# A change to a kernel

A Trainium2 kernel in Tile for eight cores. Each change is traced through the code before it is run; then its result is given, and at the end why.

## The inputs

From the reference program:

~~~python
D_MODEL = 1024
BATCH = 1
SEQ = 512
DEPTH = 1
HEAD_DIM = 64
NSA_HEADS = D_MODEL // (2 * HEAD_DIM)
NSA_KV_GROUPS = max(1, NSA_HEADS // 4)
NSA_HPG = NSA_HEADS // NSA_KV_GROUPS
NSA_CMP_LEN = 32
NSA_CMP_STRIDE = 16
NSA_CMP_HID = 128
NSA_SEL_BLOCK = 64
NSA_SEL_TOP = 16
NSA_WINDOW = 512
NSA_Q_CHUNK = 64
MOBA_HEADS = D_MODEL // (2 * HEAD_DIM)
MOBA_BLOCK = 256
MOBA_TOP = 3
MOBA_Q_CHUNK = 32
N_EXPERTS = 32
TOP_K = 4
D_FF = 1024
SWIGLU_LIMIT = 7.0
SWIGLU_ALPHA = 1.702
MOE_BLOCK = 128
EPS = 1e-6
NEG = -1e30
FORCE_SCORE = 1e4
NSA_W = NSA_HEADS * HEAD_DIM
NSA_KV_W = NSA_KV_GROUPS * HEAD_DIM
MOBA_W = MOBA_HEADS * HEAD_DIM
MIX_W = NSA_W + MOBA_W
IN_WIDTHS = (NSA_W, NSA_KV_W, NSA_KV_W, NSA_KV_W, NSA_KV_W, NSA_KV_W, NSA_KV_W,
             3 * NSA_HEADS, MOBA_W, MOBA_W, MOBA_W)
IN_W = sum(IN_WIDTHS)
kernel_name = 'hybrid_nsa_moba_moe_block'
_gather_blocks = jax.vmap(jax.vmap(lambda blocks, idx: blocks[idx]))
_drawn_inputs = setup_float32
def setup_float32(seed: int = 0) -> dict:
    key = jax.random.key(0)
    ks = jax.random.split(key, 21)
    n = jax.random.normal
    f32 = jnp.float32
    D = D_MODEL
    return {
        'x': n(ks[0], (BATCH, SEQ, D), f32),
        'c': n(ks[1], (BATCH, D), f32),
        'ada_w': n(ks[2], (DEPTH, D, 6 * D), f32) * (0.5 * D ** -0.5),
        'ada_b': n(ks[3], (DEPTH, 6 * D), f32) * 0.01,
        'ln1_g': 1.0 + 0.01 * n(ks[4], (DEPTH, D), f32),
        'ln2_g': 1.0 + 0.01 * n(ks[5], (DEPTH, D), f32),
        'w_in': n(ks[6], (DEPTH, D, IN_W), f32) * D ** -0.5,
        'nsa_q_gain': 1.0 + 0.01 * n(ks[7], (DEPTH, HEAD_DIM), f32),
        'nsa_k_gain': 1.0 + 0.01 * n(ks[8], (DEPTH, HEAD_DIM), f32),
        'nsa_cmp_pos': 0.1 * n(ks[9], (DEPTH, 2, NSA_CMP_LEN, HEAD_DIM), f32),
        'nsa_cmp_w1': n(ks[10], (DEPTH, 2, NSA_CMP_LEN * HEAD_DIM, NSA_CMP_HID), f32) * (NSA_CMP_LEN * HEAD_DIM) ** -0.5,
        'nsa_cmp_w2': n(ks[11], (DEPTH, 2, NSA_CMP_HID, HEAD_DIM), f32) * NSA_CMP_HID ** -0.5,
        'moba_q_gain': 1.0 + 0.01 * n(ks[12], (DEPTH, HEAD_DIM), f32),
        'moba_k_gain': 1.0 + 0.01 * n(ks[13], (DEPTH, HEAD_DIM), f32),
        'w_out': n(ks[14], (DEPTH, MIX_W, D), f32) * MIX_W ** -0.5,
        'router_w': n(ks[15], (DEPTH, D, N_EXPERTS), f32) * D ** -0.5,
        'router_b': 0.01 * n(ks[16], (DEPTH, N_EXPERTS), f32),
        'exp_w1': n(ks[17], (DEPTH, N_EXPERTS, D, 2 * D_FF), f32) * D ** -0.5,
        'exp_b1': 0.01 * n(ks[18], (DEPTH, N_EXPERTS, 2 * D_FF), f32),
        'exp_w2': n(ks[19], (DEPTH, N_EXPERTS, D_FF, D), f32) * D_FF ** -0.5,
        'exp_b2': 0.01 * n(ks[20], (DEPTH, N_EXPERTS, D), f32),
    }
def setup_float32(seed=0):
    import zlib
    import numpy as np
    out = dict(_drawn_inputs(seed))
    spreads = {}
    factors = {'ada_b': 3.58,
     'ln1_g': 8.0,
     'ln2_g': 4.694,
     'nsa_q_gain': 8.0,
     'nsa_k_gain': 8.0,
     'nsa_cmp_pos': 4.675,
     'moba_q_gain': 8.0,
     'moba_k_gain': 8.0,
     'router_b': 4.72,
     'exp_b1': 24.57,
     'exp_b2': 64.0}
    for name, (base, spread) in spreads.items():
        noise = np.random.default_rng([zlib.crc32(name.encode()), seed]).standard_normal(out[name].shape)
        drawn = base * np.exp(spread * noise) if base else spread * noise
        out[name] = jnp.asarray(drawn.astype(out[name].dtype))
    for name, factor in factors.items():
        out[name] = (out[name] * factor).astype(out[name].dtype)
    return out
def setup_inputs():
    return {k: jnp.asarray(v).astype(jnp.bfloat16) for k, v in setup_float32(0).items()}
~~~

## The kernel

This version passes the check below. Parts that the changes do not touch are left out, as marked.

~~~python
import numpy as np
import ml_dtypes
from contextlib import ExitStack
from concourse import bass, mybir
BF = mybir.dt.bfloat16
F32 = mybir.dt.float32
FH = mybir.dt.float16
I32 = mybir.dt.int32
ACT = mybir.ActivationFunctionType
ALU = mybir.AluOpType
AX = mybir.AxisListType
DEP = mybir.DependencyInfo(mybir.DependencyClass.Sync, mybir.DependencyReason.DATA)
GROUP = [list(range(8))]
ALL8 = ("core_a", "core_b", "hbm")
S, D, DFF, NE, EPC = 512, 1024, 1024, 32, 4
NEG = -30000.0
CAP = 128
C_ID, C_MQ, C_TRI, C_IOTA, C_CMQ, C_SEL16, C_SEL = 0, 128, 256, 384, 512, 636, 652
C_N = 908
KA = 3 * 512 + 31
WC = 579
def input_shard_spec():
    return {
        "exp_w1": (None, ALL8, None, None),
        "exp_b1": (None, ALL8, None),
        "exp_w2": (None, ALL8, None, None),
    }
# ... lines 28 to 62 left out
class Arena:
    def __init__(self, pool, start, size):
        self.pool, self.at, self.end = pool, start, start + size
    def tile(self, shape, dt, name):
        n = mybir.dt.size(dt)
        for s in shape[1:]:
            n *= s
        n = (n + 31) // 32 * 32
        assert self.at + n <= self.end, (name, self.at, n, self.end)
        t = self.pool.tile(shape, dt, name=name, offset=self.at)
        self.at += n
        return t
def kernel(tc, ins, outs):
# ... lines 76 to 81 left out
    pid = nc.sync.partition_id()
    pidg = nc.gpsimd.partition_id()
    KB = 1024
    E0 = 24 * KB
    W0 = 80 * KB
    NS = 6
    X0 = 176 * KB
    with ExitStack() as es:
        M = es.enter_context(tc.sbuf_pool(name="M", bufs=1))
        PS = es.enter_context(tc.psum_pool(name="PS", bufs=8))
        nb = [0]
        def bank(shape, dt=F32, name="bk"):
            nb[0] += 1
            return PS.tile(shape, dt, name=f"{name}{nb[0]}", tag="b")
        R0 = Arena(M, 0, E0)
        E = Arena(M, E0, W0 - E0)
        def slot_arena(i, n=1):
            return Arena(M, W0 + 16 * KB * i, 16 * KB * n)
        ident_t = R0.tile([128, 128], BF, "ident_t")
        C = R0.tile([128, C_N], BF, "C")
        ones = R0.tile([128, 128], BF, "ones")
        blk = R0.tile([128, 128], BF, "blk")
        identh = R0.tile([128, 128], FH, "identh")
        identf = R0.tile([128, 128], F32, "identf")
        epsn = {n: R0.tile([128, 1], F32, f"eps{n}") for n in (D, 64)}
        one1 = R0.tile([1, 1], FH, "one1")
        x2p = R0.tile([64, D], F32, "x2p")
        x2T = R0.tile([128, 8, 64], FH, "x2T")
        g2b = R0.tile([128, D], FH, "g2b")
        gown = R0.tile([64, NE + 1], FH, "gown")
        gn_ = R0.tile([64, NE], FH, "gn_")
        rg = R0.tile([128, 4], F32, "rg")
        GoT = R0.tile([NE, 64], FH, "GoT")
        b2s = R0.tile([NE, D], BF, "b2s")
        mod2 = R0.tile([128, 8, 4], FH, "mod2")
        m2r = R0.tile([32, 128], FH, "m2r")
        h2all = [R0.tile([128, 4, D // 2], FH, f"h2all{j}") for j in range(2)]
        gall = R0.tile([128, 4, NE + 1], FH, "gall")
        ge = R0.tile([128, 4, EPC], F32, "ge")
        mk = R0.tile([128, 4, EPC], BF, "mk")
        slot = R0.tile([128, 4, EPC], F32, "slot")
        cnti = R0.tile([1, EPC], I32, "cnti")
        ident = ident_t[:]
        EL = Arena(M, X0, 16 * KB)
        PR = EL.tile([128, 4, D], FH, "PR")
        ada1 = EL.tile([128, 8, 256], BF, "ada1")
        wo = EL.tile([128, D], BF, "wo")
        xown = EL.tile([64, D], BF, "xown")
        win = E.tile([128, 8, WC], BF, "win")
        hT = E.tile([128, 8, S], FH, "hT")
        xt = E.tile([128, 4, D], BF, "xt")
        cw1 = [E.tile([128, 8, 128], BF, f"cw1{c}") for c in range(2)]
        wog = E.tile([128, D], FH, "wog")
        c8 = E.tile([8, 128], BF, "c8")
        cw2 = E.tile([128, 2, 64], BF, "cw2")
        gn = E.tile([3, 128], BF, "gn")
        lng = E.tile([16, 128], BF, "lng")
        posr = E.tile([8, 128], BF, "posr")
        adab = E.tile([1, 768], BF, "adab")
        rw = E.tile([128, 8, NE], BF, "rw")
        rb = E.tile([1, NE], BF, "rb")
        b1r = R0.tile([128, 128], BF, "b1r")
        rwf = E.tile([128, 8, NE], F32, "rwf")
        qTT = E.tile([68, 2 * S], FH, "qTT")
        kTT = E.tile([68, KA], FH, "kTT")
        V = E.tile([128, 4, 195], FH, "V")
        one128 = E.tile([128, 1], F32, "one128")
        gates = E.tile([128, 4, 3], F32, "gates")
        pha = E.tile([128, 8, 64], FH, "pha")
        kcS = E.tile([128, S], FH, "kcS")
        cT = E.tile([128, 8], FH, "cT")
        cf = E.tile([128, 8], F32, "cf")
        ce = E.tile([128, 8], F32, "ce")
        mine1 = E.tile([128, 2], FH, "mine1")
        mine2 = E.tile([128, 4], FH, "mine2")
        mod1 = E.tile([128, 8, 2], FH, "mod1")
        ss = E.tile([128, 4], F32, "ss")
        rs = E.tile([128, 4], F32, "rs")
        lnT = E.tile([128, 16], F32, "lnT")
        gnT = E.tile([128, 3], F32, "gnT")
        posT = E.tile([128, 8], FH, "posT")
        aT = E.tile([128, 8], F32, "aT")
        bT = E.tile([128, 8], F32, "bT")
        A2T = E.tile([128, 8], F32, "A2T")
        cst = E.tile([64, NE], F32, "cst")
        sh2b = E.tile([64, D], FH, "sh2b")
        sh2T = E.tile([128, 8], F32, "sh2T")
# ... lines 169 to 173 left out
        def load(dst, src, depth=4, **kw):
            ins_ = nc.sync.dma_start(dst, src, **kw)
            if len(big) >= depth:
                tc.add_manual_dep(ins_.ins, big[-depth].ins.name, DEP, reason="shallow queue")
            big.append(ins_)
        nc.sync.dma_start(c8[:], ins["c"].rearrange("o (k p) -> (o k) p", p=128))
        nc.scalar.dma_start(ident_t[:], cin[:, C_ID:C_ID + 128])
        nc.scalar.dma_start(lng[0:8, :], ins["ln1_g"].rearrange("o (k p) -> (o k) p", p=128))
        nc.scalar.dma_start(lng[8:16, :], ins["ln2_g"].rearrange("o (k p) -> (o k) p", p=128))
        av = ins["ada_w"].rearrange("l (k p) c -> (l p) k c", p=128)
        for k in range(0, 8, 4):
            load(ada1[:, k:k + 4, :], av[:, k:k + 4, bass.ds(pid * 256, 256)])
        nc.gpsimd.dma_start(adab[:, 0:256], ins["ada_b"][:, bass.ds(pidg * 256, 256)])
        nc.gpsimd.dma_start(adab[:, 256:768], ins["ada_b"][:, bass.ds(pidg * 512 + 2048, 512)])
        xv = ins["x"].rearrange("b (i p) d -> (b p) i d", p=128)
        for i in range(4):
            load(xt[:, i, :], xv[:, i, :])
        load(C[:], cin[:, :])
        wv = ins["w_in"].rearrange("l (k p) c -> (l p) k c", p=128)
        cols = [(0, h * 64, 64), (64, h * 64 + 1304, 64), (256, g * 64 + dh * 32 + 512, 32), (288, g * 64 + dh * 32 + 640, 32),
                (320, h * 64 + 1816, 64), (128, g * 64 + 768, 64), (192, g * 64 + 1024, 64), (384, g * 64 + 896, 64), (448, g * 64 + 1152, 64),
                (512, h * 64 + 2328, 64), (576, h * 3 + 1280, 3)]
        def load_cw1():
            for c in range(2):
                cv_ = ins["nsa_cmp_w1"][0, c].rearrange("(h j q e d) n -> q h e d j n", h=2, j=8, q=2, e=2)
                for q in range(2):
                    r = 64 * q + 32 * c
                    load(cw1[c][r:r + 32, :, :], cv_[q, bass.ds(lh, 1), bass.ds(dh, 1)].rearrange("h e d j n -> (h e d) j n"))
        for n_, (dst, src, n) in enumerate(cols):
            if n_ == 5:
                load_cw1()
            load(win[:, :, dst:dst + n], wv[:, :, bass.ds(src, n)], allow_slow_non_contiguous=True)
        pieces = []
        def load_piece():
            n = len(pieces)
            e, part = divmod(n, 3)
            t = [Arena(M, W0 + 8 * KB * ((2 * n + b) % (2 * NS)), 8 * KB).tile([128, 8, 512], BF, f"w{n}_{b}") for b in range(2)]
            w1 = ins["exp_w1"][0, e].rearrange("(k p) f -> p k f", p=128)
            w2 = ins["exp_w2"][0, e].rearrange("(k p) f -> p k f", p=128)
            src = (w1[:, :, 0:1024], w1[:, :, 1024:2048], w2)[part]
            for b in range(2):
                if n == 11:
                    for j in range(2):
                        for q in range(2):
                            load(t[b][:, 4 * q:4 * q + 4, 256 * j:256 * j + 256], src[:, 4 * q:4 * q + 4, 512 * b + 256 * j:512 * b + 256 * j + 256])
                else:
                    for q in range(4):
                        load(t[b][:, 2 * q:2 * q + 2, :], src[:, 2 * q:2 * q + 2, 512 * b:512 * b + 512], depth=3 if 3 <= n < NS else 4)
            pieces.append(t)
        late = {}
        def late_loads():
            ada2 = late["ada2"] = Arena(M, E0 + 9280 + 8 * KB, 8 * KB).tile([128, 8, 512], BF, "ada2")
            for k in range(0, 8, 2):
                load(ada2[:, k:k + 2, :], av[:, k:k + 2, bass.ds(pid * 512 + 2048, 512)])
            wov = ins["w_out"].rearrange("l (s q p) c -> (l s) q p c", s=2, p=64)
            for s in range(2):
                load(wo[64 * s:64 * s + 64, :], wov[s, bass.ds(pid, 1)].rearrange("q p c -> (q p) c"))
            for _ in range(NS):
                load_piece()
        MAN = {mybir.EngineType.PE, mybir.EngineType.Activation, mybir.EngineType.DVE, mybir.EngineType.Pool}
# ... lines 234 to 238 left out
        s_h2 = cc.sems[5:]
        nc.scalar.preload_act_table_set("natural_log_exp_and_others")
        nc.vector.memset(ones[:], 1.0)
        for n in (D, 64):
            nc.vector.memset(epsn[n][:], n * 1e-6)
        nc.vector.memset(blk[:], 0.0)
        nc.vector.memset(blk[0:64, 0:64], 1.0)
        nc.vector.memset(blk[64:128, 64:128], 1.0)
        nc.vector.memset(one1[:], 1.0)
        nc.vector.memset(b1r[:], 0.0)
        for c in range(2):
            for q in range(2):
                r = 64 * q + 32 * (1 - c)
                nc.gpsimd.memset(cw1[c][r:r + 32, :, :], 0.0)
        nc.vector.memset(one128[:], 1.0)
        for r, c, nme in ((0, 0, "nsa_q_gain"), (0, 64, "moba_q_gain"), (1, 0, "nsa_k_gain"), (1, 64, "nsa_k_gain"),
                          (2, 0, "moba_k_gain"), (2, 64, "moba_k_gain")):
            nc.gpsimd.dma_start(gn[r:r + 1, c:c + 64], ins[nme][:, :])
        ea2 = ea + 2 * KB
        assert ea2 + 7 * KB <= W0, ea2
        wt = ones[:].unsqueeze(1).to_broadcast([128, 4, 128])
        pw = bank([128, S], name="pw")
        def warm(n):
            for _ in range(n):
                nc.tensor.matmul(pw[:].rearrange("p (a b) -> p a b", a=4), ones[:], wt, start=True, stop=True)
        def rsq(dst, src, n, p=128):
            nc.scalar.activation(dst, src, ACT.Ln, bias=epsn[n][0:p])
            nc.scalar.activation(dst, dst, ACT.Exp, scale=-0.5)
        warm(6)
        pt = bank([128, 8], BF)
        nc.tensor.transpose(pt[:], c8[:], ident[0:8, 0:8])
        nc.vector.tensor_copy(identh[:], ident)
        nc.vector.tensor_copy(cf[:], pt[:])
        nc.vector.tensor_scalar(ce[:], cf[:], -1.0, 80.0, ALU.mult, ALU.min)
        nc.scalar.activation(ce[:], ce[:], ACT.Exp)
        nc.vector.tensor_scalar_add(ce[:], ce[:], 1.0)
        nc.vector.reciprocal(ce[:], ce[:])
        nc.vector.tensor_mul(cT[:], cf[:], ce[:])
        def mod_part(w, off, mine, mod, n, sem):
            pm = bank([128, n])
            for c in range(n):
                for k in range(8):
                    nc.tensor.matmul(pm[:, c:c + 1], w[:, k, 128 * c:128 * c + 128], cT[:, k:k + 1], start=k == 0, stop=False)
                nc.tensor.matmul(pm[:, c:c + 1], adab[0:1, off + 128 * c:off + 128 * c + 128], one1[:], start=False, stop=True)
            nc.vector.tensor_copy(mine[:], pm[:])
            return cc.remote_dma_broadcast_einops(mod[:], mine[:], remote_sem=sem, repeat="R p c -> S p R c")
        warm(2)
        inc_mod1 = mod_part(ada1, 0, mine1, mod1, 2, s_mod1)
        warm(6)
        for c in range(2):
            pv_ = ins["nsa_cmp_pos"][0, c].rearrange("(h j q) d -> q h j d", h=2, q=2)
            for q in range(2):
                r = 64 * q + 32 * c
                nc.gpsimd.dma_start(posr[:, r:r + 32], pv_[q, bass.ds(lhg, 1), :, bass.ds(dhg * 32, 32)].rearrange("h j d -> (h j) d"))
        cc.wait_inc(s_mod1, inc_mod1, acquire=[mod1[:]])
        junk = [hT[:, 2 * b:2 * b + 2, :].rearrange("p a s -> p (a s)") for b in range(2)]
        for i in (0, 2):
            nc.scalar.activation(junk[0], xt[:, i, :], ACT.Square, accum_out=ss[:, i:i + 1])
            nc.vector.scalar_tensor_tensor(junk[1], xt[:, i + 1, :], 1.0, xt[:, i + 1, :], ALU.mult, ALU.mult, accum_out=ss[:, i + 1:i + 2])
        pt = bank([128, 16], BF)
        nc.tensor.transpose(pt[:], lng[:], ident[0:16, 0:16])
        nc.vector.tensor_copy(lnT[:], pt[:])
        m1 = mod1[:].rearrange("p r c -> p (r c)")
# ... lines 302 to 305 left out
        dx = [Arena(M, ea2 + KB * 5 + 256 * i, 256).tile([128, 128], FH, f"dx{i}") for i in range(4)]
        for i in range(4):
            nc.vector.tensor_scalar(dx[i][:], identh[:], rs[:, i:i + 1], 32.0, ALU.mult, ALU.mult)
        def ln1_chunk(k):
            ptx = bank([128, S], name="ptx")
            for i in range(4):
                nc.tensor.matmul(ptx[:, 128 * i:128 * i + 128], xt[:, i, 128 * k:128 * k + 128], dx[i][:], start=True, stop=True)
            if k % 2:
                nc.scalar.activation(hT[:, k, :], ptx[:], ACT.Identity, bias=bT[:, k:k + 1], scale=aT[:, k:k + 1])
            else:
                nc.vector.tensor_scalar(hT[:, k, :], ptx[:], aT[:, k:k + 1], bT[:, k:k + 1], ALU.mult, ALU.add)
# ... lines 317 to 321 left out
        W = 495
# ... lines 323 to 325 left out
        class Normed:
            def __init__(self, n, cols, outs_, gi):
                self.outs, self.gi, self.rows, self.cols = outs_, gi, 64 * len(outs_), cols
                self.pz = bank([self.rows, S], name="pz")
                ar = Arena(M, ea2 + 3 * KB * (n % 2), 3 * KB)
                self.sq = ar.tile([self.rows, S], BF, f"sq{n}")
                self.rr = ar.tile([self.rows, S], F32, f"rr{n}")
            def mm(self, k0, k1):
                for k in range(k0, k1):
                    nc.tensor.matmul(self.pz[:], win[:, k, self.cols:self.cols + self.rows], hT[:, k, :], start=k == 0, stop=k == 7)
            def square(self):
                nc.scalar.activation(self.sq[:], self.pz[:], ACT.Square)
            def root(self):
                rows = self.rows
                pss = bank([rows, S], name="pss")
                nc.tensor.matmul(pss[:], blk[0:rows, 0:rows], self.sq[:], start=True, stop=True)
                rsq(self.rr[:], pss[:], 64, rows)
            def scale(self, *bs):
                for b in bs:
                    dst = self.outs[b]
                    r = slice(64 * b, 64 * b + 64)
                    nc.vector.scalar_tensor_tensor(dst[0:64, :], self.pz[r, :], gnT[r, self.gi:self.gi + 1], self.rr[r, :], ALU.mult, ALU.mult)
# ... lines 348 to 378 left out
        def vproj(i):
            pB = bank([128, 195], name="pB")
            for k in range(8):
                nc.tensor.matmul(pB[:], hT[:, k, 128 * i:128 * i + 128], win[:, k, 384:579], start=k == 0, stop=k == 7)
            nc.scalar.copy(V[:, i, :], pB[:])
# ... lines 384 to 390 left out
        CA = Arena(M, ea2 + 6 * KB, W0 - ea2 - 6 * KB)
        phs = CA.tile([128, 64], FH, "phs")
# ... lines 393 to 398 left out
        def spread(off, j):
            pb = bank([128, 512], name="pb")
            for k in range(4):
                r = off + 4 * j + k
                nc.tensor.matmul(pb[:, 128 * k:128 * k + 128], identh[0:32, r:r + 1].to_broadcast([32, 128]), m2r[:], start=True, stop=True)
            return slice(512 * j, 512 * j + 512), pb
        AT = Arena(M, ea, 2 * KB)
        oT = AT.tile([128, 4, 128], FH, "oT")
        st = AT.tile([128, 4, 16], F32, "st")
        sd = AT.tile([128, 4, 31], F32, "sd")
        PTR = [ea2 + 4 * KB, ea2 + 5 * KB, E0, E0 + KB]
        Pp = Arena(M, E0 + 9280, 8 * KB).tile([128, 4, D], FH, "Pp")
        vcA = CA.tile([31, 64], FH, "vcA")
        hx = R0.tile([128, 64], F32, "hx")
        gx = R0.tile([128, 2, 31], F32, "gx")
        gu = R0.tile([128, 2, 31], F32, "gu")
        hid = CA.tile([128, 2, 31], FH, "hid")
        kcq = R0.tile([31, 64], F32, "kcq")
        kss = CA.tile([31, 1], F32, "kss")
        kcn = CA.tile([31, 64], FH, "kcn")
        att = ((qT[1], kT[2], 2), (qT[0], kT[0], 0), (qT[0], kT[1], 1))
        items = [(3, 0), (2, 0), (1, 0), (0, 0), (3, 1), (3, 2), (2, 1), (2, 2), None, (1, 1), (1, 2), (0, 1), (0, 2)]
        N = len(items)
# ... lines 422 to 437 left out
        def stage_max(n):
            ps = pss_[n]
            if items[n] is None:
                nc.vector.tensor_reduce(st[:, :, 3], ps[:], AX.X, ALU.max)
                nc.vector.tensor_scalar_max(st[:, :, 3], st[:, :, 3], -20000.0)
                nc.vector.tensor_tensor(sd[:], ps[:], st[:, :, 3:4].to_broadcast([128, 4, 31]), ALU.subtract)
            else:
                i, a = items[n]
                nc.vector.tensor_reduce(st[:, i, a:a + 1], ps[:], AX.X, ALU.max, negate=True)
        def stage_exp(n):
            ar = Arena(M, ea2 + KB * (n % 4), KB)
            ps = pss_.pop(n)
            if items[n] is None:
                P = ar.tile([128, 4, 31], FH, f"P{n}")
                nc.scalar.activation(P[:], sd[:], ACT.Exp)
            else:
                i, a = items[n]
                P = ar.tile([128, 128 * (i + 1)], FH, f"P{n}")
                nc.scalar.activation(P[:], ps[:], ACT.Exp, bias=st[:, i, a:a + 1], accum_out=st[:, i, 4 + a:5 + a])
            Ps[n] = P
        def stage_rc(n):
            if items[n] is None:
                nc.vector.tensor_reduce(st[:, :, 7], Ps[n][:], AX.X, ALU.add)
                nc.vector.tensor_scalar_max(st[:, :, 7], st[:, :, 7], 1e-20)
                nc.vector.reciprocal(st[:, :, 11], st[:, :, 7])
                nc.vector.tensor_mul(st[:, :, 11], st[:, :, 11], gates[:, :, 0])
            else:
                i, a = items[n]
                nc.vector.reciprocal(st[:, i, 8 + a:9 + a], st[:, i, 4 + a:5 + a])
        def stage_norm(n):
            P = Ps[n]
            if items[n] is None:
                nc.vector.tensor_mul(P[:], P[:], st[:, :, 11:12].to_broadcast([128, 4, 31]))
            else:
                i, a = items[n]
                rc = st[:, i, 8 + a:9 + a]
                if a:
                    nc.vector.tensor_scalar(P[:], P[:], rc, gates[:, i, a:a + 1], ALU.mult, ALU.mult)
                else:
                    nc.vector.tensor_scalar_mul(P[:], P[:], rc)
        def stage_t(n):
            P = Ps.pop(n)
            rows, w = (31, 512) if items[n] is None else (128, 128 * (items[n][0] + 1))
            ptp = pts_[n] = bank([rows, w], FH, "ptp")
            for j in range(w // 128):
                src = P[:, j, :] if items[n] is None else P[:, 128 * j:128 * j + 128]
                nc.tensor.transpose(ptp[:, 128 * j:128 * j + 128], src, identh[:])
        def stage_copy(n):
            ptp = pts_.pop(n)
            PT = PTs[n] = Arena(M, PTR[n % 4], KB).tile(list(ptp.shape), FH, f"PT{n}")
            if n in DVE_COPY:
                nc.vector.tensor_copy(PT[:], ptp[:])
            else:
                nc.scalar.copy(PT[:], ptp[:])
        def first(rows):
            r = rows not in begun
            begun.add(rows)
            return r
        def stage_pv(n):
            PT = PTs.pop(n)
            if items[n] is None:
                nc.tensor.matmul(poT[0:64, :, :].rearrange("p i t -> p (i t)"), vcA[:], PT[:], start=first(0), stop=True, skip_group_check=True)
                return
            i, a = items[n]
            r = 0 if a else 64
            for j in range(i + 1):
                nc.tensor.matmul(poT[r:r + 64, i, :], V[:, j, 64 * att[a][2]:64 * att[a][2] + 64], PT[:, 128 * j:128 * j + 128], start=first(r), stop=j == i, skip_group_check=True)
        def fin_a(i):
            nc.vector.tensor_copy(oT[:, i, :], poT[:, i, :])
        def fin_b(i):
            for j in range(2):
                sl = slice(512 * j, 512 * j + 512)
                pp = bank([128, 512], name="pp")
                nc.tensor.matmul(pp[:], oT[:, i, :], wog[:, sl], start=True, stop=True)
                if j or i >= 2:
                    nc.scalar.copy(Pp[:, i, sl], pp[:])
                else:
                    nc.vector.tensor_copy(Pp[:, i, sl], pp[:])
            o_sent.append(cc.remote_dma_broadcast_einops(PR[:, i, :], Pp[:, i, :], remote_sem=s_pr, rearrange="R (S t) c -> S (R t) c"))
        def cmp0():
            cc.wait_inc(s_pha, inc_pha, acquire=[pha[:]])
            pg4 = pha[:, bass.ds(pidg // 4 * 4, 4), :]
            for d in range(3):
                nc.gpsimd.tensor_add(hx[:], pg4[:, d + 1, :], pg4[:, 0, :] if d == 0 else hx[:])
            for c in range(2):
                nc.gpsimd.tensor_scalar(gx[:, c, :], hx[:, 32 * c:32 * c + 31], hx[:, 32 * c + 31:32 * c + 32], None, ALU.add)
            nc.gpsimd.tensor_mul(gu[:], gx[:], gx[:])
            nc.gpsimd.tensor_scalar(gu[:], gu[:], 0.044715, 1.0, ALU.mult, ALU.add)
            nc.gpsimd.tensor_mul(gu[:], gu[:], gx[:])
            nc.gpsimd.tensor_scalar(gu[:], gu[:], -2.0 * 0.7978845608028654, 43.0, ALU.mult, ALU.min)
            nc.gpsimd.dma_start(rw[:], ins["router_w"].rearrange("l (k p) e -> (l p) k e", p=128))
            nc.gpsimd.dma_start(rb[:], ins["router_b"][:, :])
        def cmp1():
            nc.scalar.activation(gu[:], gu[:], ACT.Exp)
            nc.scalar.activation(gu[:], gu[:], ACT.Ln, bias=one128[:])
            nc.scalar.activation(gu[:], gu[:], ACT.Exp, scale=-1.0)
            nc.gpsimd.tensor_mul(hid[:], gu[:], gx[:])
        def cmp2():
            pk = pos_["pk"] = bank([31, 2, 64], name="pk")
            for c in range(2):
                nc.tensor.matmul(pk[:, c, :], hid[:, c, :], cw2[:, c, :], start=True, stop=True)
            nc.scalar.activation(kcq[:], pk[:, 0, :], ACT.Square, accum_out=kss[:])
            rsq(kss[:], kss[:], 64, 31)
            nc.vector.tensor_copy(vcA[:], pk[:, 1, :])
        def cmp3():
            pk = pos_["pk"]
            nc.vector.tensor_scalar_mul(kcn[:], pk[:, 0, :], kss[:])
        def cmp4():
            pkt = bank([64, 31], FH, "pkt")
            nc.tensor.transpose(pkt[:], kcn[:], identh[0:31, 0:31])
            nc.vector.tensor_scalar_mul(kTc[0:64, :], pkt[:], gnT[0:64, 1:2])
        def mod_a():
            cc.wait_inc(s_mod2, pos_["m2"], acquire=[mod2[:]])
            pm2 = bank([32, 128], FH, "pm2")
            nc.tensor.transpose(pm2[:], m2, identh[:])
            nc.vector.tensor_copy(m2r[:], pm2[:])
            nc.gpsimd.tensor_scalar(A2T[:], m2[:, 16:24], 1.0, 32.0, ALU.add, ALU.mult)
            nc.gpsimd.tensor_mul(A2T[:], A2T[:], lnT[:, 8:16])
            nc.gpsimd.tensor_copy(sh2T[:], m2[:, 8:16])
        def mod_b(j):
            sl, pb = spread(0, j)
            nc.vector.tensor_mul(wog[:, sl], pb[:], wo[:, sl])
        def mod_c():
            nc.gpsimd.tensor_copy(rwf[:], rw[:])
            for i in range(4):
                nc.gpsimd.dma_start(xown[16 * i:16 * i + 16, :], ins["x"][0, bass.ds(pidg * 16 + 128 * i, 16), :])
            nc.gpsimd.dma_start(b1r[0:64, :], ins["exp_b1"].rearrange("l e (c p) -> (l e c) p", p=128))
            nc.gpsimd.dma_start(b2s[:], ins["exp_b2"].rearrange("l e d -> (l e) d"))
        def mod_d(j):
            sl, pb = spread(8, j)
            (nc.vector.tensor_copy, nc.scalar.copy)[j](sh2b[:, sl], pb[0:64, :])
        def mod_e():
            pcs = bank([64, NE], name="pcs")
            for k in range(8):
                nc.tensor.matmul(pcs[:], sh2T[:, k:k + 1].to_broadcast([128, 64]), rwf[:, k, :], start=k == 0, stop=False)
            nc.tensor.matmul(pcs[:], ones[0:1, 0:64], rb[:], start=False, stop=True)
            nc.vector.tensor_copy(cst[:], pcs[:])
        def mod2_mm(half):
            w = late["ada2"]
            if not half:
                pos_["pm"] = bank([128, 4], name="pm")
            pm = pos_["pm"]
            for c in (2 * half, 2 * half + 1):
                for k in range(8):
                    nc.tensor.matmul(pm[:, c:c + 1], w[:, k, 128 * c:128 * c + 128], cT[:, k:k + 1], start=k == 0, stop=False)
                nc.tensor.matmul(pm[:, c:c + 1], adab[0:1, 256 + 128 * c:384 + 128 * c], one1[:], start=False, stop=True)
            if half:
                nc.vector.tensor_copy(mine2[:], pm[:])
                pos_["m2"] = cc.remote_dma_broadcast_einops(mod2[:], mine2[:], remote_sem=s_mod2, repeat="R p c -> S p R c")
        def gate_exp():
            nc.gpsimd.tensor_scalar(gf, V[:, :, 192:195], -1.0, 80.0, ALU.mult, ALU.min)
            nc.scalar.activation(gf, gf, ACT.Exp)
            nc.vector.tensor_scalar_add(gf, gf, 1.0)
            nc.vector.reciprocal(gf, gf)
        DVE_COPY = {9, 10, 11, 12}
# ... lines 593 to 597 left out
        for i in (3, 2, 1, 0):
            s0 = max(free, c_step[(i, 2)], c_step[None])
            for d, f in enumerate((fin_a, fin_b)):
                extra.setdefault(s0 + d, []).append(lambda i=i, f=f: f(i))
            free = s0 + 1
        o_sent = []
        def at(f, n):
            if 0 <= n < N:
                f(n)
        for n in range(max(max(extra), N + 5) + 1):
            at(stage_s, n)
            at(stage_max, n - 1)
# ... lines 610 to 614 left out
            at(stage_pv, n - 5)
            warm((0, 0, 1, 2, 2, 3, 2, 2, 2)[n] if n < 9 else 1)
            for f in extra.get(n, []):
                f()
        L = Arena(M, E0, 9280 + 8 * KB)
        x2a = L.tile([128, 8, 64], F32, "x2a")
        h2x = L.tile([64, D], FH, "h2x")
        sq2 = L.tile([128, 8, 64], BF, "sq2")
        x2h = L.tile([128, 8, 64], FH, "x2h")
        r2 = L.tile([64, 1], F32, "r2")
        lg = L.tile([64, NE], F32, "lg")
        m8 = L.tile([64, 8], F32, "m8")
        nm = L.tile([64, 1], F32, "nm")
        ex = L.tile([64, NE], F32, "ex")
        gs = L.tile([64, 1], F32, "gs")
        px2 = [bank([128, 4, 64], name="px2") for _ in range(2)]
        for k in range(8):
            nc.tensor.matmul(px2[k // 4][:, k % 4, :], xown[:, 128 * k:128 * k + 128], ident[0:64, 0:64], start=k % 4 == 0, stop=False, skip_group_check=True)
        mod_d(0)
        mod_d(1)
        mod_e()
        warm(10)
        cc.wait_inc(s_pr, sum(o_sent), acquire=[PR[:]])
        for i in (3, 2, 1, 0):
            for k in range(8):
                nc.tensor.matmul(px2[k // 4][:, k % 4, 16 * i:16 * i + 16], PR[:, i, 128 * k:128 * k + 128], C[:, C_SEL16:C_SEL16 + 16], start=False, stop=True, skip_group_check=True)
        kh = [slice(0, 4), slice(4, 8)]
        nc.scalar.activation(sq2[:, kh[0], :], px2[0][:], ACT.Square)
        nc.scalar.activation(sq2[:, kh[1], :], px2[1][:], ACT.Square)
        for b in (1, 0):
            nc.vector.tensor_mul(x2a[:, kh[b], :], px2[b][:], A2T[:, kh[b]].unsqueeze(2).to_broadcast([128, 4, 64]))
        warm(3)
        pss = bank([64, 1], name="pss2")
        for k in range(8):
# ... lines 649 to 651 left out
        for n, k in enumerate((4, 5, 6, 7, 0, 1, 2, 3)):
            nc.tensor.matmul(pl[:], x2a[:, k, :], rwf[:, k, :], start=n == 0, stop=n == 7)
        nc.scalar.copy(x2h[:], x2a[:])
        warm(1)
        pts = []
        for j in range(2):
# ... lines 658 to 660 left out
            pts.append(pt)
        nc.vector.scalar_tensor_tensor(lg[:], pl[:], r2[:], cst[:], ALU.mult, ALU.add)
        nc.vector.max(m8[:], lg[:])
        nc.vector.tensor_scalar_mul(nm[:], m8[:, 0:1], -1.0)
        nc.scalar.activation(ex[:], lg[:], ACT.Exp, bias=nm[:])
        for b in range(2):
            nc.scalar.copy(x2T[:, kh[b], :], px2[b][:])
        def h2_half(j):
            nc.vector.scalar_tensor_tensor(h2x[:, 512 * j:512 * j + 512], pts[j][:].rearrange("p k n -> p (k n)"), r2[:],
                                           sh2b[:, 512 * j:512 * j + 512], ALU.mult, ALU.add)
        nc.vector.scalar_tensor_tensor(gown[:, 0:NE], lg[:], m8[:, 3:4], ex[:], ALU.is_ge, ALU.mult, accum_out=gs[:])
        nc.vector.tensor_copy(gown[:, NE:NE + 1], gs[:])
        inc_g = cc.remote_dma_broadcast_einops(gall[:], gown[:], remote_sem=s_g, repeat="R (i t) c -> S (R t) i c", sizes={"i": 4})
# ... lines 674 to 676 left out
            inc_h2.append(cc.remote_dma_broadcast_einops(h2all[j][:], h2x[:, 512 * j:512 * j + 512], remote_sem=s_h2[j], repeat="R (i t) c -> S (R t) i c", sizes={"i": 4}))
        nc.vector.reciprocal(gs[:], gs[:])
        nc.vector.tensor_scalar_mul(gn_[:], gown[:, 0:NE], gs[:])
        for j in range(2):
            sl, pb = spread(24, j)
            nc.scalar.copy(g2b[:, sl], pb[:])
        px = bank([64, 8, 128], FH, name="pt3")
        for k in range(8):
            nc.tensor.transpose(px[:, k, :], x2T[:, k, :], identh[:])
        warm(3)
        cc.wait_inc(s_g, inc_g, acquire=[gall[:]])
        nc.scalar.preload_act_table_set("silu_and_others")
        E = Arena(M, E0, W0 - E0)
        XT = E.tile([128, EPC, 8, 128], BF, "XT")
        YT = E.tile([128, 8, 128], FH, "YT")
        GT = E.tile([128, EPC, 4, 128], FH, "GT")
        Y = E.tile([128, EPC, D], FH, "Y")
        us = [E.tile([128, 2, 8, 128], F32, f"u{b}") for b in range(2)]
        sg = E.tile([128, 8, 128], F32, "sg")
        hhs = [E.tile([128, 8, 128], BF, f"hh{b}") for b in range(2)]
        sel = E.tile([128, EPC, 4, 128], BF, "sel")
        selg = E.tile([128, 4, 128], FH, "selg")
        own = gall[:, :, bass.ds(vp * 4, 4)]
        nc.vector.tensor_scalar(mk[:], own, 0.0, None, ALU.is_gt)
        pp = bank([128, 5, EPC], name="rank")
        for i in (4, 0, 1, 2, 3):
            for j in range(i):
                nc.tensor.matmul(pp[:, i, :], ones[:], mk[:, j, :], start=j == 0, stop=i == 4 and j == 3)
            if i < 4:
                nc.tensor.matmul(pp[:, i, :], C[:, C_TRI:C_TRI + 128], mk[:, i, :], start=i == 0, stop=True)
        nc.vector.tensor_scalar(cnti[:], pp[0:1, 4, :], 1.0, float(CAP), ALU.max, ALU.min)
        nc.vector.scalar_tensor_tensor(slot[:], pp[:, 0:4, :], 1.0, mk[:], ALU.add, ALU.mult)
        sh_pe, sh_bc, sh_ve = {}, {}, {}
        def shapes(e):
            for eng in (nc.tensor, nc.vector):
                n = eng.value_load(cnti[0:1, e:e + 1], min_val=1, max_val=CAP)
                r0, r1 = eng.shape_register(2 * e), eng.shape_register(2 * e + 1)
                if eng is nc.tensor:
                    eng.move_shape([r0, r1], [[(1, n)], [(0, n)]])
                    sh_pe[e], sh_bc[e] = r0, r1
                else:
                    eng.move_shape([r0], [[(1, n), (128, 4)]])
                    sh_ve[e] = r0
        def make_sel(e):
            for i in range(4):
                nc.vector.tensor_scalar(sel[:, e, i, :], C[:, C_IOTA:C_IOTA + 128], slot[:, i, e:e + 1], None, ALU.is_equal)
        def gather(e):
            for q in range(2):
                if e == 0:
                    cc.wait_inc(s_h2[q], inc_h2[q], acquire=[h2all[q][:]])
                px = bank([128, 4, 128], name="pxd")
                for kk in range(4):
                    k = 4 * q + kk
                    for i in range(4):
                        nc.tensor.matmul(px[:, kk, :].shape_from_register(sh_pe[e]), h2all[q][:, i, 128 * kk:128 * kk + 128],
                                         sel[:, e, i, :].shape_from_register(sh_pe[e]), start=i == 0, stop=i == 3)
                nc.vector.tensor_copy(XT[:, e, 4 * q:4 * q + 4, :].shape_from_register(sh_ve[e]), px[:].shape_from_register(sh_ve[e]))
        def make_gt(e):
            for i in range(4):
                nc.gpsimd.tensor_scalar(selg[:, i, :], sel[:, e, i, :], ge[:, i, e:e + 1], None, ALU.mult)
            pg = bank([128, 512], FH, "pg")
            for i in range(4):
                nc.tensor.transpose(pg[:, 128 * i:128 * i + 128], selg[:, i, :], identh[:])
            nc.scalar.copy(GT[:, e, :, :].rearrange("p i t -> p (i t)"), pg[:])
        def up(e, s):
            u, hh, w = us[e % 2], hhs[e % 2], pieces[3 * e + s]
            for m4 in range(2):
                mr = slice(4 * m4, 4 * m4 + 4)
                pu = bank([128, 4, 128], name="pu")
                for mm in range(4):
                    m = 4 * m4 + mm
                    o = pu[:, mm, :].shape_from_register(sh_pe[e])
                    for k in range(8):
                        nc.tensor.matmul(o, w[m4][:, k, 128 * mm:128 * mm + 128], XT[:, e, k, :].shape_from_register(sh_pe[e]), start=k == 0, stop=False)
                    c = 16 * e + 8 * s + m
                    nc.tensor.matmul(o, b1r[:], C[:, C_ID + c:C_ID + c + 128].shape_from_register(sh_bc[e]), start=False, stop=True)
                src, dst = pu[:].shape_from_register(sh_ve[e]), u[:, s, mr, :].shape_from_register(sh_ve[e])
                if s == 0:
                    nc.vector.tensor_scalar(dst, src, 7.0, None, ALU.min)
                    nc.scalar.activation(sg[:, mr, :], u[:, 0, mr, :], ACT.Silu, scale=1.702)
                else:
                    nc.vector.tensor_scalar(dst, src, 7.0, -7.0, ALU.min, ALU.max)
                    nc.vector.scalar_tensor_tensor(hh[:, mr, :], u[:, 1, mr, :], 1.0, sg[:, mr, :], ALU.add, ALU.mult)
            return hh
        def down(e, hh, sl):
            n = sl.stop - sl.start
            py = bank([128, n], name="py")
            for k in range(8):
                nc.tensor.matmul(py[:], hh[:, k, :], pieces[3 * e + 2][sl.start // 512][:, k, sl.start % 512:sl.start % 512 + n], start=k == 0, stop=k == 7)
            nc.vector.tensor_mul(Y[:, e, sl], py[:], g2b[:, sl])
        def down_t(e, hh):
            w = pieces[3 * e + 2]
            for m4 in range(2):
                py = bank([128, 4, 128], name="pyt")
                for mm in range(4):
                    m = 4 * m4 + mm
                    for k in range(8):
                        nc.tensor.matmul(py[:, mm, :].shape_from_register(sh_pe[e]), w[m4][:, k, 128 * mm:128 * mm + 128],
                                         hh[:, k, :].shape_from_register(sh_pe[e]), start=k == 0, stop=k == 7)
                nc.vector.tensor_copy(YT[:, 4 * m4:4 * m4 + 4, :].shape_from_register(sh_ve[e]), py[:].shape_from_register(sh_ve[e]))
        def turn(e):
            pt = bank([128, D], FH, name="pty")
            for m in range(8):
                nc.tensor.transpose(pt[:, 128 * m:128 * m + 128], YT[:, m, :], identh[:])
            for j in range(2):
                sl = slice(512 * j, 512 * j + 512)
                nc.vector.tensor_mul(Y[:, e, sl], pt[:, sl], g2b[:, sl])
        def pre_combine():
            TA = slot_arena(0, 2)
            Pacc = TA.tile([128, 4, D], FH, "Pacc")
            for j in range(2):
                sl = slice(512 * j, 512 * j + 512)
                for i in range(4):
                    pf = bank([128, 512], name="pf")
                    for f in range(3):
                        nc.tensor.matmul(pf[:], GT[:, f, i, :], Y[:, f, sl], start=f == 0, stop=f == 2)
                    nc.scalar.copy(Pacc[:, i, sl], pf[:])
            return TA, Pacc
        make_sel(0)
        shapes(0)
        for b in range(2):
            nc.gpsimd.memset(us[b][:], 0.0)
        nc.gpsimd.memset(sg[:], 0.0)
        nc.gpsimd.memset(YT[:], 0.0)
        warm(3)
        gather(0)
        col.close()
        XA = Arena(M, X0, 16 * KB)
        NQ, CW = 4, 256
        PR2 = [XA.tile([128, 4, CW], FH, f"PR2{j}") for j in range(NQ)]
        allo = [XA.tile([128, 4, CW], BF, f"allo{j}") for j in range(NQ)]
        cc = col.enter_context(tc.collective(replica_groups=GROUP, shared_outs=[t[:] for t in PR2 + allo], sems=2 * NQ))
        nc.vector.reciprocal(rg[:], gall[:, :, NE])
        nc.vector.tensor_scalar_mul(rg[:], rg[:], 1.0 / 1.702)
        nc.vector.tensor_mul(ge[:], own, rg[:].unsqueeze(2).to_broadcast([128, 4, EPC]))
        def owner_rows():
            pob = []
            pgo = bank([NE, 64], FH, name="pgo")
            nc.tensor.transpose(pgo[:], gn_[:], identh[0:64, 0:64])
            nc.vector.tensor_copy(GoT[:], pgo[:])
            for j in range(2):
                po = bank([64, 512], name="pob")
                nc.tensor.matmul(po[:], GoT[:], b2s[:, 512 * j:512 * j + 512], start=True, stop=True)
                pob.append(po)
            for j in range(2):
                sl = slice(512 * j, 512 * j + 512)
                nc.vector.tensor_mul(x2p[:, sl], pob[j][:], g2b[0:64, sl])
                nc.vector.tensor_add(x2p[:, sl], x2p[:, sl], px[:, 4 * j:4 * j + 4, :].rearrange("p k n -> p (k n)"))
        for e in range(EPC):
            if e == 3:
                turn(e - 1)
                TA, Pacc = pre_combine()
            up(e, 0)
            if 0 < e < 3:
                turn(e - 1)
            if e + 1 < EPC:
                make_sel(e + 1)
                shapes(e + 1)
            hh = up(e, 1)
            if e == 0:
                owner_rows()
            if e + 1 < EPC:
                gather(e + 1)
            make_gt(e)
            if e < 3:
                down_t(e, hh)
            while len(pieces) < 12 and len(pieces) < NS + 3 * (e + 1):
                load_piece()
        P2 = [TA.tile([128, 4, CW], FH, f"P2{j}") for j in range(NQ)]
        fin = [TA.tile([64, CW], BF, f"fin{j}") for j in range(NQ)]
# ... lines 847 to 849 left out
        def down_chunk(j):
            sl = slice(CW * j, CW * j + CW)
            pf[j] = [bank([128, 2, CW], name="pfl") for _ in range(2)]
            for i in (2, 3):
                nc.tensor.matmul(pf[j][1][:, i % 2, :], identh[:], Pacc[:, i, sl], start=i == 2, stop=False, skip_group_check=True)
            down(3, hh, sl)
        def partial(j):
            sl = slice(CW * j, CW * j + CW)
            for i in range(4):
                nc.tensor.matmul(pf[j][i // 2][:, i % 2, :], GT[:, 3, i, :], Y[:, 3, sl], start=i == 0, stop=True, skip_group_check=True)
            nc.vector.tensor_add(P2[j][:, 0:2, :], pf[j][0][:], Pacc[:, 0:2, sl])
            nc.scalar.copy(P2[j][:, 2:4, :], pf[j][1][:])
            incs[j] = cc.remote_dma_broadcast_einops(PR2[j][:], P2[j][:], remote_sem=cc.sems[2 * j], rearrange="R (S t) i c -> S (R t) i c")
        def reduce_chunk(j):
            sl = slice(CW * j, CW * j + CW)
            cc.wait_inc(cc.sems[2 * j], incs[j], acquire=[PR2[j][:]])
            po = bank([64, CW], name="pored")
            for i in range(4):
                nc.tensor.matmul(po[:], C[:, C_SEL + 64 * i:C_SEL + 64 * i + 64], PR2[j][:, i, :], start=i == 0, stop=i == 3)
            nc.vector.tensor_add(fin[j][:], po[:], x2p[:, sl])
            incs[4 + j] = cc.remote_dma_broadcast_einops(allo[j][:], fin[j][:], remote_sem=cc.sems[2 * j + 1], repeat="R (i t) c -> S (R t) i c", sizes={"i": 4})
        def store(j):
            cc.wait_inc(cc.sems[2 * j + 1], incs[4 + j], acquire=[allo[j][:]])
            nc.sync.dma_start(ov[:, :, CW * j:CW * j + CW], allo[j][:])
# ... lines 874 to 879 left out
~~~

## The check

Each version is built for the chip and then run in the instruction-level simulator with its race detector on. The run must end, and the outputs must be finite and agree with the reference within bounds. A version can fail by a data race, a semaphore race, a deadlock, NaN or inf, wrong values, a read of memory that it has not written, or a refusal by the build. The simulator fills memory that was never written with NaN and refuses most reads of bytes that still belong to an earlier tile. Tile gives a tile its slot at its first write; tiles of one tag take their slots in the order in which the code first writes them, while other ready work may be reordered; a deadlock over slots is found when the kernel is built.

## Change 1, to the kernel above

~~~diff
--- before.py
+++ after.py
@@ -121,6 +121,8 @@
         mk = R0.tile([128, 4, EPC], BF, "mk")
         slot = R0.tile([128, 4, EPC], F32, "slot")
         cnti = R0.tile([1, EPC], I32, "cnti")
+        b1T = R0.tile([128, 64], F32, "b1T")
+        b1p = R0.tile([128, 64], F32, "b1p")
         ident = ident_t[:]
         EL = Arena(M, X0, 16 * KB)
         PR = EL.tile([128, 4, D], FH, "PR")
@@ -632,6 +634,10 @@
             nc.tensor.matmul(px2[k // 4][:, k % 4, :], xown[:, 128 * k:128 * k + 128], ident[0:64, 0:64], start=k % 4 == 0, stop=False, skip_group_check=True)
         mod_d(0)
         mod_d(1)
+        pbt = bank([128, 64], BF, name="pbt")
+        nc.tensor.transpose(pbt[:], b1r[0:64, :], ident[0:64, 0:64])
+        nc.vector.tensor_copy(b1T[:], pbt[:])
+        nc.vector.tensor_scalar_add(b1p[:], b1T[:], 1.0)
         mod_e()
         warm(10)
         cc.wait_inc(s_pr, sum(o_sent), acquire=[PR[:]])
@@ -683,7 +689,7 @@
         px = bank([64, 8, 128], FH, name="pt3")
         for k in range(8):
             nc.tensor.transpose(px[:, k, :], x2T[:, k, :], identh[:])
-        warm(3)
+        warm(4)
         cc.wait_inc(s_g, inc_g, acquire=[gall[:]])
         nc.scalar.preload_act_table_set("silu_and_others")
         E = Arena(M, E0, W0 - E0)
@@ -739,21 +745,28 @@
                 nc.tensor.transpose(pg[:, 128 * i:128 * i + 128], selg[:, i, :], identh[:])
             nc.scalar.copy(GT[:, e, :, :].rearrange("p i t -> p (i t)"), pg[:])
         def up(e, s):
-            u, hh, w = us[e % 2], hhs[e % 2], pieces[3 * e + s]
+            u, hh, w = us[e // 3], hhs[e % 2], pieces[3 * e + s]
             for m4 in range(2):
                 mr = slice(4 * m4, 4 * m4 + 4)
                 pu = bank([128, 4, 128], name="pu")
+                c0 = 16 * e + 8 * s + 4 * m4
                 for mm in range(4):
-                    m = 4 * m4 + mm
                     o = pu[:, mm, :].shape_from_register(sh_pe[e])
                     for k in range(8):
-                        nc.tensor.matmul(o, w[m4][:, k, 128 * mm:128 * mm + 128], XT[:, e, k, :].shape_from_register(sh_pe[e]), start=k == 0, stop=False)
-                    c = 16 * e + 8 * s + m
-                    nc.tensor.matmul(o, b1r[:], C[:, C_ID + c:C_ID + c + 128].shape_from_register(sh_bc[e]), start=False, stop=True)
+                        nc.tensor.matmul(o, w[m4][:, k, 128 * mm:128 * mm + 128], XT[:, e, k, :].shape_from_register(sh_pe[e]), start=k == 0, stop=e < 3 and k == 7)
+                    if e == 3:
+                        nc.tensor.matmul(o, b1r[:], C[:, C_ID + c0 + mm:C_ID + c0 + mm + 128].shape_from_register(sh_bc[e]), start=False, stop=True)
                 src, dst = pu[:].shape_from_register(sh_ve[e]), u[:, s, mr, :].shape_from_register(sh_ve[e])
+                if e < 3:
+                    bias = (b1T, b1p)[s][:, c0:c0 + 4].unsqueeze(2).to_broadcast([128, 4, 128])
+                    src = dst = u[:, s, mr, :]
+                    nc.vector.tensor_tensor(dst, pu[:], bias, ALU.add)
                 if s == 0:
                     nc.vector.tensor_scalar(dst, src, 7.0, None, ALU.min)
                     nc.scalar.activation(sg[:, mr, :], u[:, 0, mr, :], ACT.Silu, scale=1.702)
+                elif e < 3:
+                    nc.vector.tensor_scalar(dst, src, 8.0, -6.0, ALU.min, ALU.max)
+                    nc.vector.tensor_mul(hh[:, mr, :], u[:, 1, mr, :], sg[:, mr, :])
                 else:
                     nc.vector.tensor_scalar(dst, src, 7.0, -7.0, ALU.min, ALU.max)
                     nc.vector.scalar_tensor_tensor(hh[:, mr, :], u[:, 1, mr, :], 1.0, sg[:, mr, :], ALU.add, ALU.mult)
@@ -793,6 +806,7 @@
                     nc.scalar.copy(Pacc[:, i, sl], pf[:])
             return TA, Pacc
         make_sel(0)
+        warm(3)
         shapes(0)
         for b in range(2):
             nc.gpsimd.memset(us[b][:], 0.0)
@@ -809,24 +823,29 @@
         nc.vector.reciprocal(rg[:], gall[:, :, NE])
         nc.vector.tensor_scalar_mul(rg[:], rg[:], 1.0 / 1.702)
         nc.vector.tensor_mul(ge[:], own, rg[:].unsqueeze(2).to_broadcast([128, 4, EPC]))
-        def owner_rows():
-            pob = []
+        pob = []
+        def owner_a():
             pgo = bank([NE, 64], FH, name="pgo")
             nc.tensor.transpose(pgo[:], gn_[:], identh[0:64, 0:64])
-            nc.vector.tensor_copy(GoT[:], pgo[:])
+            nc.scalar.copy(GoT[:], pgo[:])
+        def owner_b():
             for j in range(2):
                 po = bank([64, 512], name="pob")
                 nc.tensor.matmul(po[:], GoT[:], b2s[:, 512 * j:512 * j + 512], start=True, stop=True)
                 pob.append(po)
+        def owner_c():
             for j in range(2):
                 sl = slice(512 * j, 512 * j + 512)
                 nc.vector.tensor_mul(x2p[:, sl], pob[j][:], g2b[0:64, sl])
                 nc.vector.tensor_add(x2p[:, sl], x2p[:, sl], px[:, 4 * j:4 * j + 4, :].rearrange("p k n -> p (k n)"))
+        owner_a()
         for e in range(EPC):
             if e == 3:
                 turn(e - 1)
                 TA, Pacc = pre_combine()
             up(e, 0)
+            if e == 0:
+                owner_b()
             if 0 < e < 3:
                 turn(e - 1)
             if e + 1 < EPC:
@@ -834,7 +853,7 @@
                 shapes(e + 1)
             hh = up(e, 1)
             if e == 0:
-                owner_rows()
+                owner_c()
             if e + 1 < EPC:
                 gather(e + 1)
             make_gt(e)
~~~

### Trace

1. Hunks, in the diff's order.
- R0 gains `b1T` and `b1p`, each [128, 64] F32, ahead of `b1r`, `hx` and the later R0 tiles.
- After `mod_d(1)`: a bank `pbt` [128, 64] BF of tag "b", one transpose of `b1r[0:64, :]`, a copy to `b1T`, an add of 1 to `b1p`.
- `warm(3)` becomes `warm(4)` before the `s_g` wait.
- `up`: `us[e // 3]` replaces `us[e % 2]`. The bias matmul remains for e == 3 only. For e < 3 a full-width Vector add reads `pu[:]` and a broadcast of `b1T` or `b1p`; the clamp and product change to match.
- `warm(3)` is added after `make_sel(0)`.
- `owner_rows` is split into `owner_a`, `owner_b` and `owner_c`, called before the loop, after `up(0, 0)` and after `up(0, 1)`.

2. Does R0 still fit in 24576 bytes? ident_t 256, C 1824 and ones, blk, identh 768 make 2848. identf 512, eps 64 and one1 32 make 3456. x2p 4096, x2T 1024 and g2b 2048 make 10624. gown 96, gn_ 64, rg 32, GoT 128 make 10944. b2s 2048, mod2 64, m2r 256 make 13312. h2all 8192 makes 21504. gall 288, ge 64, mk 32, slot 64, cnti 32 make 21984. The new pair adds 512: 22496. b1r 256, hx 256, gx 256, gu 256, kcq 256 end at 23776. That leaves 800 bytes; whether an omitted line takes R0 space is not visible. On the printed lines it fits.

3. Is `b1r` written before the new transpose? Its memset to 0.0 is early, and `mod_c` issues `nc.gpsimd.dma_start(b1r[0:64, :], ...)`. `mod_c` is defined for the attention loop's `extra`, whose filling is partly left out; `mod_e` after it already reads `rwf`, which `mod_c` also writes. Tile orders the transpose after the DMA through the tile's access history. The row index is (e c), 4 * 16 = 64 rows, so the transpose gives `b1T[p, 16e + c]`, of 64 columns.

4. Legality of the new preparation. The transpose has a bf16 input and bf16 output, which the Trainium skill's PSUM page allows (a transpose writes the input dtype uncast). The output is 64 even, unit-step elements. Vector reads bf16 PSUM and writes F32 SBUF. The new bank does not disturb the open `px2` sums, since `first_mm` clears bits in its own 2 KiB bank only. Live banks there are at most `pw`, two `px2`, a `pb` or two and `pbt`: six of eight. Nothing is wrong here.

5. The index in `up`. c0 = 16e + 8s + 4*m4. For e=0, s=0, m4=0 it is 0; for e=1, s=1, m4=1 it is 28; for e=2, s=1, m4=1 it is 44, so the slice is 44:48. The old column was c = 16e + 8s + 4*m4 + mm, the same. For e=3 the kept matmul uses c0 + mm, from 48 to 63. The bias arithmetic agrees.

6. The arithmetic of the clamp. For s=1 the add gives h + b + 1, clamped by 8 and -6, which equals clamp(h + b, -7, 7) + 1; times `sg` this is the old product. For s=0 the upper clamp at 7 precedes Silu as before. The valid columns come out right.

7. Matmul groups. With e < 3, `stop=e < 3 and k == 7` closes the group at the last weight matmul; with e=3 the bias matmul closes it. Each mm starts again with `start=k == 0` on its own columns of one bank, after the preceding group has finished, so clearing bits costs no data. Closed.

8. The extent written in `pu`. The matmul output is `o = pu[:, mm, :].shape_from_register(sh_pe[e])`. `shapes` loads n from `cnti[0:1, e:e + 1]` and sets `[[(1, n)], ...]`, so each mm writes columns 0..n-1 of its 128. n is the expert's token count held within 1..128. 512 tokens, 4 choices and 32 experts give an average of 64. With n = 64, columns 64..127 of every mm block get nothing from this tile: 4 * 64 * 4 = 1024 of the bank's 2048 bytes per partition.

9. The extent read from `pu`. Before the change, `src = pu[:].shape_from_register(sh_ve[e])`, pattern `[(1, n), (128, 4)]`, exactly the written columns. That form is still computed, but for e < 3 the added line is `nc.vector.tensor_tensor(dst, pu[:], bias, ALU.add)`, with no register shape: 4 blocks of 128 columns. Is there some other writer of columns n..127 in this `pu`? No memset of `pu` is present, and the removed bias matmul also used a width of n. `pu` is a fresh `bank(...)` per (e, s, m4). So the read passes over bytes which this tile never wrote.

10. What do those bytes hold? The pool has 8 slots under tag "b", and many tiles have passed through most of them, such as `pxd`, `pb`, `px2` and `pp`. The unwritten columns therefore hold an earlier tile's data, or NaN if nothing ever reached them. The check refuses most reads of bytes that still belong to an earlier tile. The first such read is in `up(0, 0)` with m4 = 0, as soon as expert 0 of a core has n < 128.

11. Can it be harmless because the columns go unused? The numbers would be: `us[0]` serves e = 0, 1, 2 and is wholly overwritten; `hh` columns beyond n are skipped by `down_t`, which takes `hh[:, k, :].shape_from_register(sh_pe[e])`. `us[1]`, zeroed by the memset, is kept for e = 3, where `down` reads all 128 columns of `hh`. So the output would not take up the garbage. The refusal, however, concerns the read itself, and the add performs it. Could n be 128 for the first three experts on every core? That needs twice the average load on all of them, 24 experts times 128 = 3072 picks against 2048 available, so it is impossible.

12. The reuse of `us[0]` by consecutive experts. `sg` and `us[0]` are written again in e=1 after e=0's `tensor_mul` read them; Tile tracks these as write-after-read. Only overlap is lost.

13. The owner split. `owner_a` needs `gn_` and `ident`-type tiles, written earlier, and `nc.scalar.copy` of PSUM to FH SBUF is legal; the ScalarE skill page puts copy in every table set. `owner_b` writes two `pob` banks, held across `up(0, 1)`. Held then: `px` ("pt3"), `pob` twice and possibly `pw`, so 4 slots are left for `pu`. `owner_c` then reads all three and frees them. No wait cycle over slots arises. `g2b`, `b2s` and `x2p` have the same writers and readers as before, and no remote semaphore is touched.

14. The extra `warm` calls write `pw` again with `start=True, stop=True`. `pw` already lives to the `warm(3)` just before `gather(0)`, so its lifetime does not grow.

15. Weighing. The space, the bias layout, the arithmetic, the banks and the owner split hold on the printed lines. The one fault is the full-width `pu[:]` read over columns that only a width-n matmul filled. It occurs on every schedule, since the pick total rules out n = 128 throughout. The expected failure is a refused read of stale or unwritten PSUM bytes; the remaining doubt is whether the check tracks those bytes finely enough, because the output itself does not depend on them.

Verdict before the run: it reads memory that it has not written, or goes out of bounds (chance of passing: 23 in 100).

### Result

The version read memory that it had not written, or went out of bounds.

~~~text
concourse.bass_interp.WorkerFailure: Worker process crashed during simulation: 1 (exit code 1), 2 (exit code 1), 3 (exit code 1), 4 (exit code 1), 5 (exit code 1), 6 (exit code 1), 7 (exit code 1), 8 (exit code 1)
Worker 1 raised RuntimeError: Attempt to read data for psum tensor pu85_1241 (id: 85) accessed memory that's potentially conflicting with
- pb79_1095 (line 95, id: 79)
(The other workers' errors are in this exception's `raised`, and on stderr.)
~~~

## Trying a fix

Steps 9 and 10 found this fault. `pu85` is the first `pu`, in `up(0, 0)` with m4 = 0. `pb79`, to which line 95 and id 79 belong, is the bank of `spread(24, 1)`: `pt3`, `rank`, two `pxd` and `pgo` take counts 80 to 84 between them.

~~~diff
--- before.py
+++ after.py
@@ -760,6 +760,7 @@
                 if e < 3:
                     bias = (b1T, b1p)[s][:, c0:c0 + 4].unsqueeze(2).to_broadcast([128, 4, 128])
+                    nc.vector.tensor_copy(dst, src)
                     src = dst = u[:, s, mr, :]
-                    nc.vector.tensor_tensor(dst, pu[:], bias, ALU.add)
+                    nc.vector.tensor_tensor(dst, src, bias, ALU.add)
                 if s == 0:
                     nc.vector.tensor_scalar(dst, src, 7.0, None, ALU.min)
~~~

Only the n written columns now leave `pu`, by the register-shaped copy that `gather` and `down_t` already use. The bias add then runs at full width on `us[0]`, which the memset fills, so its unused columns stay finite and `down_t` skips them. No tile, bank or matmul is added. The remaining risk is a fault beyond `up(0, 0)` that the stopped run hid; the arithmetic and the owner split show none. Chance of passing: 87 in 100.

The patched version passed the check.

The run confirms that reading only the written columns of `pu` removes the refused read, and shows no second fault; the patched version was not run on a chip. The patch cures the fault and adds no order by hand. It gives up the direct add out of PSUM: the first three experts take 12 more Vector copies. The bias stays off TensorE for them, as the change wanted.

## Why change 1 failed

The deciding rule comes from the check's statement: most reads of bytes that still belong to an earlier tile are refused, and the add's read of `pu[:]` is one, whether or not the values are used later. Before the change, `src = pu[:].shape_from_register(sh_ve[e])` gave every Vector read of `pu` the width that the matmuls wrote; for e < 3 the change left that `src` unused.

Only the checker objects, by the code: `down_t` takes `hh[:, k, :].shape_from_register(sh_pe[e])`, and expert 3, whose `hh` is read in full, used the zeroed `us[1]`. That chip outcome was not run.

The trace in hindsight. The forecast of the trace was right. Steps 8 to 10 decided it, and they hold: a width-n write, the full `pu[:]` read, and a slot that had held other tiles; step 10 even listed `pb`. The result settles step 15's doubt whether the check tracks bytes finely enough. Step 11's bound recounts: 24 x 128 = 3072 picks against 512 x 4 = 2048, so not every core can be spared. Steps 2 and 3 rest partly on left-out lines: whether one of them takes R0 space, and the filling of `extra`. The patched version passed with those parts of the change unaltered.

To carry over. When an operation on a tile written through a shape register is replaced by another, check that the new operand reads only elements that this tile has had written, by the same register shape or after a write of the rest, as the memset gives `us[0]`; a broadcast bias operand makes the shape easy to drop. Check this even if the extra columns are never used.
